# A change to a kernel

A Trainium2 kernel in raw Bass. Each change is traced through the code before it is run; then its result is given, and at the end why.

## The inputs

From the reference program:

~~~python
D_MODEL = 1024
BATCH = 1
SEQ = 2048
DEPTH = 1
EPS = 1e-6
HEAD_DIM = 64
GLA_HEADS = 4
GLA_DK = 48
GLA_DV = 96
GLA_WIDTH = GLA_HEADS * GLA_DV
GLA_GATE_RANK = 16
GLA_GATE_TEMP = 16.0
GLA_CHUNK = 64
LRU_WIDTH = 256
LRU_BLOCKS = 8
LRU_BLOCK = LRU_WIDTH // LRU_BLOCKS
LRU_C = 8.0
LRU_CONV = 4
SWA_HEADS = 6
SWA_WIDTH = SWA_HEADS * HEAD_DIM
DILATED_PATTERNS = ((128, 1), (512, 4), (2048, 16))
SWA_BLOCK = 128
ROPE_THETA = 500000.0
ROPE_DIM = HEAD_DIM // 4
MIX_WIDTH = GLA_WIDTH + LRU_WIDTH + SWA_WIDTH
FFN_DIM = 2816
FFN_CONV = 3
IN_SPLITS = (GLA_HEADS * GLA_DK, GLA_HEADS * GLA_DK, GLA_WIDTH, GLA_WIDTH, GLA_GATE_RANK,
             LRU_WIDTH, LRU_WIDTH, SWA_WIDTH, SWA_WIDTH, SWA_WIDTH)
IN_COLS = sum(IN_SPLITS)
kernel_name = 'hymba_style_gla_rglru_dilated_swa_trunk'
_drawn_inputs = setup_inputs
def setup_inputs(seed: int = 0) -> dict:
    key = jax.random.key(seed)
    ks = jax.random.split(key, 22)
    a0 = jax.random.uniform(ks[12], (DEPTH, LRU_WIDTH), jnp.float32, minval=0.9, maxval=0.999)
    a_base = a0 ** (1.0 / LRU_C)
    lru_lambda = jnp.log(a_base) - jnp.log1p(-a_base)
    return {
        'x': jax.random.normal(ks[0], (BATCH, SEQ, D_MODEL), jnp.float32),
        'norm_mix': _gain(ks[1], (DEPTH, D_MODEL)),
        'w_in': _normal(ks[2], (DEPTH, D_MODEL, IN_COLS), D_MODEL ** -0.5),
        'gla_w_gate': _normal(ks[3], (DEPTH, GLA_GATE_RANK, GLA_HEADS * GLA_DK), GLA_GATE_RANK ** -0.5),
        'gla_b_gate': _normal(ks[4], (DEPTH, GLA_HEADS * GLA_DK), 0.1),
        'gla_norm': _gain(ks[5], (DEPTH, GLA_DV)),
        'lru_conv_w': _normal(ks[6], (DEPTH, LRU_CONV, LRU_WIDTH), LRU_CONV ** -0.5),
        'lru_conv_b': _normal(ks[7], (DEPTH, LRU_WIDTH), 0.02),
        'lru_w_a': _normal(ks[8], (DEPTH, LRU_BLOCKS, LRU_BLOCK, LRU_BLOCK), LRU_BLOCK ** -0.5),
        'lru_b_a': _normal(ks[9], (DEPTH, LRU_WIDTH), 0.1),
        'lru_w_x': _normal(ks[10], (DEPTH, LRU_BLOCKS, LRU_BLOCK, LRU_BLOCK), LRU_BLOCK ** -0.5),
        'lru_b_x': _normal(ks[11], (DEPTH, LRU_WIDTH), 0.1),
        'lru_lambda': lru_lambda,
        'lru_norm': _gain(ks[13], (DEPTH, LRU_WIDTH)),
        'swa_norm': _gain(ks[14], (DEPTH, SWA_WIDTH)),
        'w_out': _normal(ks[15], (DEPTH, MIX_WIDTH, D_MODEL), MIX_WIDTH ** -0.5),
        'norm_ffn': _gain(ks[16], (DEPTH, D_MODEL)),
        'ffn_w_up': _normal(ks[17], (DEPTH, D_MODEL, 2 * FFN_DIM), D_MODEL ** -0.5),
        'ffn_conv_w': _normal(ks[18], (DEPTH, FFN_CONV, 2 * FFN_DIM), FFN_CONV ** -0.5),
        'ffn_conv_b': _normal(ks[19], (DEPTH, 2 * FFN_DIM), 0.02),
        'ffn_w_down': _normal(ks[20], (DEPTH, FFN_DIM, D_MODEL), FFN_DIM ** -0.5),
        'norm_final': _gain(ks[21], (D_MODEL,)),
    }
def setup_inputs(seed=0):
    import zlib
    import numpy as np
    out = dict(_drawn_inputs(seed))
    spreads = {}
    factors = {'gla_b_gate': 4.209, 'lru_b_a': 5.98, 'lru_b_x': 4.622, 'ffn_conv_b': 4.633}
    for name, (base, spread) in spreads.items():
        noise = np.random.default_rng([zlib.crc32(name.encode()), seed]).standard_normal(out[name].shape)
        drawn = base * np.exp(spread * noise) if base else spread * noise
        out[name] = __import__('jax').numpy.asarray(drawn.astype(out[name].dtype))
    for name, factor in factors.items():
        out[name] = (out[name] * factor).astype(out[name].dtype)
    return out
~~~

## The kernel

This version passes the check below. Parts that the changes do not touch are left out, as marked.

~~~python
from contextlib import ExitStack
import numpy as np
import concourse.bass as bass
# ... lines 4 to 10 stand in the diff
P = 128
D = 1024
KT = D // P
S = 2048
# ... lines 15 to 18 left out
TILES = 23
# ... lines 20 to 32 left out
def input_projection(nc, x_t, norm_gain, w_tiles, proj_t):
    with ExitStack() as ctx:
        used = []
        ctx.callback(free_semaphores, nc, used)
        def sb(name, shape, dt=F32):
            return ctx.enter_context(nc.sbuf_tensor("ip_" + name, shape, dt))
# ... lines 39 to 93 left out
        def _(sp):
# ... lines 95 to 109 left out
            def store_first(n):
                sp.wait_ge(bank_free, 8 + n + 1)
                sp.dma_start(proj_t[n % 2][:, blk(n // 2)], staged[:, n % 2, :]).then_inc(stored[n % 2], 16)
            def store_tile(t):
                for b in range(BLOCKS):
                    sp.wait_ge(bank_free, BLOCKS * t + (8 + b + 1))
                    sp.dma_start(proj_t[t][:, blk(b)], staged[:, b % 2, :]).then_inc(stored[b % 2], 16)
# ... lines 117 to 155 left out
        def _(act):
            def weights_high(t, p, multiplied):
# ... lines 158 to 160 left out
                act.activation(w_hi[:, p, :, :], w_raw[:, :, :], ACT.Copy).then_inc(w_hi_ready, 1)
            def high(b):
                if b == 0:
                    act.wait_ge(x_first_loaded, 16)
                for k in range(KT):
                    if k == (KT // 2 if b == 0 else 0):
                        act.wait_ge(x_loaded[b % 2], 16 * (b // 2 + 1))
                    act.activation(x_hi[:, k, blk(b)], x_in[:, b % 2, k, :], ACT.Copy).then_inc(hi_ready, 1)
# ... lines 169 to 174 left out
            def root(b):
                act.wait_ge(sum_done, b + 1)
                act.activation(rstd[:, blk(b)], banks[SUM_BANK[b]][:, :], ACT.Sqrt, bias=eps[:, :],
                               scale=1.0 / D).then_inc(std_ready, 1)
# ... lines 179 to 198 left out
        def _(dve):
# ... lines 200 to 215 left out
            def drain(n, bank, b, use):
                dve.wait_ge(product_done, n + 1)
                dve.wait_ge(stored[bank % 2], 16 * (use + 1))
                dve.tensor_tensor(staged[:, bank % 2, :], banks[bank][:, :], rstd[:, blk(b)], ALU.mult).then_inc(bank_free, 1)
# ... lines 220 to 245 left out
        def _(pe):
            pe.wait_ge(consts_ready, 2)
            def project(n, bank, p, b):
                pe.wait_ge(bank_free, n + 1)
                product(pe, banks[bank][:, :],
                        [w_hi[:, p, k, :] for k in range(KT)], [w_lo[:, p, k, :] for k in range(KT)],
                        [x_hi[:, k, blk(b)] for k in range(KT)], [x_lo[:, k, blk(b)] for k in range(KT)],
                        (x_ready,) if isinstance(n, int) and n == 0 else None).then_inc(product_done, 1)
# ... lines 254 to 284 left out
            with pe.Fori(0, TURNS) as i:
                tile(2 * i + 3, 1)
                tile(2 * i + 4, 0)
HEADS = 6
HD = 64
GROUPS = HEADS // 2
DILATIONS = (1, 4, 16)
SPAN = 128
PAIRED = 32
SINGLE = 16
OW = HD + 1
ROW = HEADS * (OW + 1)
NEG = HEADS * OW
def attention_blocks():
    for pat, dil in enumerate(DILATIONS):
# ... lines 300 to 306 stand in the diff
        def sb(name, shape, dt=F32):
            return ctx.enter_context(nc.sbuf_tensor("at_" + name, shape, dt))
        def sem(name):
            used.append(nc.alloc_semaphore("at_" + name))
            return used[-1]
# ... lines 312 to 336 stand in the diff
        q_in, k_in, v_in = sem("q_in"), sem("k_in"), sem("v_in")
        rotated = sem("rotated")
        times_cos = sem("times_cos")
        times_sin = sem("times_sin")
        roped = sem("roped")
        staged = sem("staged")
        q_staged = sem("q_staged")
        scores_ready = sem("scores_ready")
        max_ready = sem("max_ready")
        probs_ready = sem("probs_ready")
# ... lines 347 to 350 left out
        v_ready = sem("v_ready")
        o_done = sem("o_done")
        o_ready = sem("o_ready")
        stored = [sem(f"stored{i}") for i in range(2)]
        block = ctx.enter_context(nc.Block())
        blocks = list(attention_blocks())
        @block.sync
# ... lines 358 to 370 stand in the diff
                first = dil * SPAN * b + r
                rows = o_scratch[pat, first:first + dil * (SPAN - 1) + 1:dil, :]
                sp.wait_ge(o_ready, 2 * j + 6)
                sp.dma_start(rows, o_sb[:, j % 2, :]).then_inc(stored[j % 2], 16)
            for p in range(2):
                sp.wait_ge(stored[p], 16 * len(blocks) // 2)
# ... lines 377 to 382 stand in the diff
        def _(pool):
            pool.wait_ge(rope_in, 32)
            for a, loaded in enumerate((q_in, k_in)):
                pool.wait_ge(loaded, 16)
                with pool.Fori(0, BLOCKS // 2) as i:
# ... lines 388 to 394 left out
            for j, (pat, r, b) in enumerate(blocks):
                dil = DILATIONS[pat]
                first = dil * SPAN * b + r
# ... lines 398 to 400 left out
                if pat < 2:
                    prev = first - dil * SPAN if b else first
                    pool.tensor_copy(k_s[:, j % 2, :, 0:SPAN], tokens(1, prev, dil)).then_inc(staged, 1)
                    pool.tensor_copy(k_s[:, j % 2, :, SPAN:2 * SPAN], tokens(1, first, dil)).then_inc(staged, 1)
                else:
                    pool.tensor_copy(k_s[:, j % 2, :, 0:SPAN], tokens(1, first, dil)).then_inc(staged, 1)
                pool.tensor_copy(v_s[:, j % 2, :, :], tokens(2, first, dil)).then_inc(staged, 1)
        def staged_after(j, wide):
            return 3 * j + 3 if wide else 2 * j + (2 + PAIRED)
        @block.scalar
        def _(act):
            def neg_at(slot, hh, g):
                return neg[:, slot, 2 * g + hh:2 * g + hh + 1]
            def exps(j, slot, wide, g, fresh):
                width = (2 if wide else 1) * SPAN
                act.wait_ge(max_ready, GROUPS * j + (g + 1))
# ... lines 417 to 424 stand in the diff
                act.wait_ge(pt_done, GROUPS * j + 2)
                if not fresh:
                    act.wait_ge(o_done, j)
                act.activation(probs_t[:, 1, 0:n], t_bank[(slot + 1) % 2][:, 0:n], ACT.Copy).then_inc(pt_odd, 1)
# ... lines 429 to 437 stand in the diff
                    act.wait_ge(o_done, j)
# ... lines 439 to 445 stand in the diff
            for j in range(len(blocks)):
                wide = j < PAIRED
                if j == PAIRED:
                    turned_odd(j - 1, 1, True, False)
                for g in range(GROUPS):
                    exps(j, j % 2, wide, g, j == 0)
                    if g == 1 and j and j != PAIRED:
                        turned_odd(j - 1, 1 - j % 2, wide, j == 1)
                take_values(j)
                if j + 2 < len(blocks):
                    stage_queries(j + 2)
            turned_odd(PAIRED + SINGLE - 1, 1, False, False)
        @block.vector
        def _(dve):
            dve.sem_inc(o_ready, 4)
            dve.sem_inc(roped, 2)
            dve.sem_inc(times_sin, 2)
            for slot in range(2):
                dve.memset(v_tok[:, slot, :, :], 1.0).then_inc(v_ready, 1)
            dve.wait_ge(rope_in, 32)
            for a in range(2):
                with dve.Fori(0, BLOCKS // 2) as i:
                    for m in range(2 * GROUPS):
# ... lines 469 to 472 left out
                        dve.tensor_tensor(rope_s[:, m % 2, :], s_bank[m % 2][:, :], cos_sin[:, 1, at], ALU.mult).then_inc(times_sin, 1)
                        dve.wait_ge(times_sin, n + 3)
                        dve.wait_ge(times_cos, n + 1)
                        dve.tensor_tensor(qkv[:, a, m % GROUPS, at], rope_c[:, m % 2, :], rope_s[:, m % 2, :],
# ... lines 477 to 486 stand in the diff
                if not fresh:
                    dve.wait_ge(o_done, j)
                dve.tensor_copy(probs_t[:, g, 0:n], t_bank[(slot + g) % 2][:, 0:n]).then_inc(pt_even, 1)
            def take_sums(j, slot, uses):
# ... lines 491 to 497 stand in the diff
                for g in range(GROUPS):
                    if g == 0 and j:
                        dve.wait_ge(o_ready, 2 * j + 2)
                    maxima(j, slot, wide, g)
            def body(j, slot, wide, uses, last_fresh=False):
                if not last_fresh:
                    dve.wait_ge(o_ready, 2 * j + 2)
                maxima(j, slot, wide, 0)
                turned_even(j - 1, 1 - slot, wide, 0, last_fresh)
                maxima(j, slot, wide, 1)
                turned_even(j - 1, 1 - slot, wide, 2, last_fresh)
                maxima(j, slot, wide, 2)
                take_sums(j - 1, 1 - slot, uses)
            def finish(j, slot, wide):
                turned_even(j, slot, wide, 0, False)
# ... lines 513 to 531 stand in the diff
            pe.wait_ge(rope_in, 32)
            for a, loaded in enumerate((q_in, k_in)):
                pe.wait_ge(loaded, 16)
                with pe.Fori(0, BLOCKS // 2) as i:
                    for m in range(2 * GROUPS):
# ... lines 537 to 543 stand in the diff
                for g in range(GROUPS):
                    ins = pe.transpose(v_bank[:, g * SPAN:(g + 1) * SPAN], v_s[:, slot, g, :], idf[:, :])
                ins.then_inc(vt_done, 1)
            def scores(j, slot, wide, g, fresh):
# ... lines 548 to 566 stand in the diff
                if g == 2:
                    pe.wait_ge(pt_even, 2 * j + 1)
                elif not fresh:
                    pe.wait_ge(pt_odd, j) if g == 0 else pe.wait_ge(pt_even, 2 * j)
                for c in range(4 if wide else 2):
                    ins = pe.transpose(t_bank[(slot + g) % 2][:, c * SPAN:(c + 1) * SPAN],
                                       probs[:, g, c * SPAN:(c + 1) * SPAN], idf[:, :])
                ins.then_inc(pt_done, 1)
            def sums(j, slot, wide, g):
                if g == 1:
                    pe.wait_ge(pt_odd, j + 1)
                else:
# ... lines 579 to 588 stand in the diff
                    else:
                        ins = pe.matmul(out, probs_t[:, g, hh * SPAN:(hh + 1) * SPAN], v_tok[:, slot, h, :], start=True, stop=True)
                if g == GROUPS - 1:
                    ins.then_inc(o_done, 1)
            def body(j, slot, wide, last_fresh=False):
                scores(j, slot, wide, 0, False)
                turn_probs(j - 1, 1 - slot, wide, 0, last_fresh)
                scores(j, slot, wide, 1, False)
                turn_probs(j - 1, 1 - slot, wide, 1, last_fresh)
                sums(j - 1, 1 - slot, wide, 0)
                turn_probs(j - 1, 1 - slot, wide, 2, last_fresh)
                scores(j, slot, wide, 2, False)
                sums(j - 1, 1 - slot, wide, 1)
                turn_v(j, slot, wide)
                sums(j - 1, 1 - slot, wide, 2)
            def start(j, slot, wide, fresh):
                for g in range(GROUPS):
                    scores(j, slot, wide, g, fresh)
                turn_v(j, slot, wide)
            def finish(j, slot, wide):
                for g in range(GROUPS):
                    turn_probs(j, slot, wide, g, False)
                    if g:
                        sums(j, slot, wide, g - 1)
# ... lines 613 to 627 stand in the diff
DV = 96
GP = GH // 2
CH = 128
# ... lines 631 to 634 left out
AW = GH * DV
def gated_linear_attention(nc, proj_t, gate_w, gate_b, chunk_starts, causal, ident, norm_gain, mix_t):
    with ExitStack() as ctx:
        used = []
        ctx.callback(free_semaphores, nc, used)
        def sb(name, shape, dt=F32):
            return ctx.enter_context(nc.sbuf_tensor("gl_" + name, shape, dt))
# ... lines 642 to 651 left out
        keep = sb("keep", [P, 2, CH], mybir.dt.uint32)
        idf = sb("idf", [P, P])
# ... lines 654 to 670 left out
        v_tok = sb("v_tok", [P, 2, AW])
# ... lines 672 to 680 left out
        def bank(name):
            return ctx.enter_context(nc.psum_tensor("gl_bank_" + name, [P, NB], F32))
        z_bank, v_bank, k_bank, st_bank = bank("z"), bank("v"), bank("k"), bank("st")
        s_bank = [bank(f"s{i}") for i in range(2)]
        o_bank = [bank(f"o{i}") for i in range(2)]
        consts_in = sem("consts_in")
# ... lines 687 to 704 left out
        o_ready = sem("o_ready")
# ... lines 706 to 721 left out
        def _(sp):
            def load(n, p):
                at = bass.ds(n * NB, NB)
                sp.dma_start(low_rank[:, p, :], proj_t[T_AQ, GLR_ROW:GLR_ROW + RANK, at]).then_inc(low_rank_loaded[p], 16)
                sp.dma_start(q_in[:, p, :, :], proj_t[T_AQ:T_AQ + 2, :, at].rearrange("g p s -> p g s")).then_inc(loaded[p], 16)
                sp.dma_start(k_in[:, p, :, :], proj_t[T_AK:T_AK + 2, :, at].rearrange("g p s -> p g s")).then_inc(loaded[p], 16)
                sp.dma_start(v_in[:, p, :, :], proj_t[T_AV:T_AV + 3, :, at].rearrange("g p s -> p g s")).then_inc(loaded[p], 16)
            for dst, src in ((w_gate[:, :, :], gate_w), (b_gate[:, :], gate_b), (starts[:, :], chunk_starts),
                             (keep[:, :, :], causal), (idf[:, :], ident), (gain[:, :], norm_gain)):
                sp.dma_start(dst, src).then_inc(consts_in, 16)
# ... lines 732 to 734 left out
            sp.dma_start(gate_r[:, :, :], proj_t[T_AR:T_AR + 3].rearrange("g p s -> p g s")).then_inc(r_loaded, 16)
# ... lines 736 to 745 left out
        def _(pe):
            pe.wait_ge(consts_in, 16 * 6)
# ... lines 748 to 762 left out
            def inner(c, chunk, p):
                if c:
                    pe.wait_ge(scores_ready, c)
                for h in range(GH):
                    m, b = h // 2, h % 2
                    rows = slice(64 * b, 64 * b + DK)
# ... lines 769 to 785 left out
            def output(c, chunk, p):
                pe.wait_ge(scores_ready, c + 1)
                if c:
                    pe.wait_ge(o_ready, c)
# ... lines 790 to 820 left out
        def _(act):
            act.wait_ge(consts_in, 16 * 6)
            def gate(n):
                for m in range(GP):
# ... lines 825 to 828 left out
                    act.activation(z[:, m, :], z_bank[:, :], ACT.Identity, bias=b_gate[:, m:m + 1]).then_inc(z_copied, 1)
# ... lines 830 to 832 left out
                act.activation(z_abs[:, :, :], z_abs[:, :, :], ACT.Exp, scale=-1.0).then_inc(act_step, 1)
                act.wait_ge(act_step, 2 * n + 1)
                act.activation(z_abs[:, :, :], z_abs[:, :, :], ACT.Ln, bias=1.0).then_inc(act_step, 1)
            def exps(n):
# ... lines 837 to 841 left out
                act.activation(e_cum[:, n % 2, :, :], cum[:, :, :], ACT.Exp, scale=1.0 / TEMP).then_inc(exps_ready, 1)
                act.wait_ge(dve_step, PRE * n + 5)
                act.activation(e_mid[:, :, :], to_mid[:, :, :], ACT.Exp, scale=1.0 / TEMP).then_inc(exps_ready, 1)
                act.activation(e_mid_inv[:, :, :], to_mid[:, :, :], ACT.Exp, scale=-1.0 / TEMP).then_inc(exps_ready, 1)
                act.wait_ge(dve_step, PRE * n + 8)
                act.activation(to_end[:, :, :], to_end[:, :, :], ACT.Exp, scale=1.0 / TEMP).then_inc(exps_ready, 1)
                act.activation(to_border[:, :, :], to_border[:, :, :], ACT.Exp, scale=1.0 / TEMP).then_inc(exps_ready, 1)
            def tokens(c):
                act.wait_ge(turned, c + 1)
                if c >= 2:
                    act.wait_ge(o_done, c - 1)
                act.activation(v_tok[:, c % 2, :], v_bank[:, 0:AW], ACT.Copy)
                act.activation(k_tok[:, c % 2, :, :], k_bank[:, 0:GP * P].rearrange("p (m k) -> p m k", m=GP), ACT.Copy
                               ).then_inc(tok_ready, 1)
# ... lines 856 to 897 left out
        def _(dve):
# ... lines 899 to 929 left out
            def factors(n, p):
# ... lines 931 to 934 left out
                scale = DK ** -0.5
# ... lines 936 to 950 left out
            def mask(c):
# ... lines 952 to 1011 left out
LTAPS = 4
C_TAP, C_BIAS, C_BA, C_BX, C_LAM, C_NORM = 0, 4, 5, 6, 7, 8
def recurrent_and_patterns(nc, proj_t, consts, gate_w, o_scratch, ident, swa_gain, mix_t):
    TURNS = S // (2 * P)
    PATS = len(DILATIONS)
    CW = HEADS * HD
    with ExitStack() as ctx:
        used = []
        ctx.callback(free_semaphores, nc, used)
        def sb(name, shape, dt=F32):
            return ctx.enter_context(nc.sbuf_tensor(name, shape, dt))
# ... lines 1023 to 1039 left out
        rows = sb("cb_rows", [P, 2, PATS, 2, ROW])
        neg = sb("cb_neg", [P, PATS, S // P, HEADS])
# ... lines 1042 to 1051 left out
        idf = sb("cb_idf", [P, P])
# ... lines 1053 to 1145 left out
        def _(dve):
# ... lines 1147 to 1150 left out
            def log_weights():
                dve.wait_ge(neg_in, 16 * PATS)
                dve.tensor_tensor(low[:, :, :], neg[:, 0, :, :], neg[:, 1, :, :], ALU.min).then_inc(prepared, 1)
                dve.wait_ge(prepared, 1)
                dve.tensor_tensor(low[:, :, :], low[:, :, :], neg[:, 2, :, :], ALU.min).then_inc(prepared, 1)
                dve.wait_ge(prepared, 2)
                for a in range(PATS):
                    dve.tensor_tensor(weight[:, a, :, :], low[:, :, :], neg[:, a, :, :], ALU.subtract).then_inc(prepared, 1)
# ... lines 1159 to 1179 left out
            def sum_squares(i):
                dve.wait_ge(squared, i + 1)
                dve.tensor_reduce(ss[:, 2 * i:2 * i + 2], o_squares[:, i % 2, :, :], AX.X, ALU.add).then_inc(summed, 1)
            def conv(m):
                dve.wait_ge(last_tap_ready, m + 1)
                dve.wait_ge(x_loaded[m], 16)
                for t in range(LTAPS - 1):
                    if t:
                        dve.wait_ge(conv_step, (LTAPS - 1) * m + t)
                    dve.scalar_tensor_tensor(out=xc[:, m, :], in0=x_in[:, m, t:t + S], scalar=c[:, m, t:t + 1], in1=xc[:, m, :],
                                             op0=ALU.mult, op1=ALU.add).then_inc(conv_step, 1)
            def softplus():
# ... lines 1192 to 1194 left out
                dve.tensor_tensor(sp8[:, :, 1:2], sp8[:, :, 1:2], sp8[:, :, 2:3], ALU.add).then_inc(small, 1)
# ... lines 1196 to 1203 left out
            def recurrence(m):
# ... lines 1205 to 1208 left out
                dve.tensor_tensor_scan(xc[:, m, :], r[:, m, :], root[:, m, :], 0.0, ALU.mult, ALU.add).then_inc(h_ready, 1)
# ... lines 1210 to 1274 left out
        def _(act):
            act.wait_ge(lr_consts_in, 32)
            for m in range(LT):
                act.wait_ge(x_loaded[m], 16)
                act.activation(xc[:, m, :], x_in[:, m, LTAPS - 1:], ACT.Identity, bias=c[:, m, C_BIAS:C_BIAS + 1],
                               scale=c[:, m, LTAPS - 1:LTAPS]).then_inc(last_tap_ready, 1)
            act.activation(sp8[:, :, 0:1], c[:, :, C_LAM:C_LAM + 1], ACT.Abs).then_inc(small_act, 1)
            act.wait_ge(small_act, 1)
            act.activation(sp8[:, :, 0:1], sp8[:, :, 0:1], ACT.Exp, scale=-1.0).then_inc(small_act, 1)
            act.wait_ge(small_act, 2)
            act.activation(sp8[:, :, 1:2], sp8[:, :, 0:1], ACT.Ln, bias=1.0).then_inc(small_act, 1)
            act.wait_ge(prepared, 2 + PATS)
            act.activation(weight[:, :, :, :], weight[:, :, :, :], ACT.Exp).then_inc(weight_ready, 1)
            for m in range(LT):
                for s, (dst, bias) in enumerate(((r, C_BA), (i_x, C_BX))):
                    for b in range(BLOCKS):
                        n = (LT * m + s) * BLOCKS + b
                        act.wait_ge(gates_done, n + 1)
                        act.activation(dst[:, m, blk(b)], lr_banks[n % 2][:, :], ACT.Sigmoid,
                                       bias=c[:, m, bias:bias + 1]).then_inc(gates_ready, 1)
            act.wait_ge(small, 4)
            act.wait_ge(gates_ready, 4 * BLOCKS)
            for m in range(LT):
                act.activation(root[:, m, :], r[:, m, :], ACT.Tanh, scale=sp8[:, m, 2:3]).then_inc(tanh_ready, 1)
            for m in range(LT):
                act.wait_ge(tanh_ready, m + 1)
                act.activation(r[:, m, :], r[:, m, :], ACT.Exp, scale=sp8[:, m, 3:4]).then_inc(a_ready, 1)
# ... lines 1302 to 1312 left out
            for b in range(BLOCKS):
                act.wait_ge(sums_done, b + 1)
                act.activation(lr_rstd[:, blk(b)], lr_banks[b % 2][:, :], ACT.Sqrt, bias=eps[:, :], scale=1.0 / LW).then_inc(lr_std_ready, 1)
            act.wait_ge(summed, TURNS)
            act.activation(cb_rstd[:, :], ss[:, :], ACT.Sqrt, bias=eps[:, :], scale=1.0 / CW).then_inc(cb_std_ready, 1)
            act.wait_ge(cb_consts_in, 32)
            for b in range(BLOCKS):
# ... lines 1320 to 1322 left out
                for g in range(GROUPS):
                    act.activation(out[:, b % 2, g, :], cb_banks[GROUPS * (b % 2) + g][:, :], ACT.Copy, scale=gain[:, g:g + 1]
                                   ).then_inc(cb_out_ready, 1)
        @block.tensor
        def _(pe):
# ... lines 1328 to 1346 left out
            for t in range(S // P):
                b = t // 4
                pe.wait_ge(o_n_ready, t + 1)
                if b >= 2 and t % 4 == 0:
                    pe.wait_ge(cb_out_ready, GROUPS * (b - 1))
                for g in range(GROUPS):
# ... lines 1353 to 1360 stand in the diff
    rope = np.zeros((P, 2, S), np.float32)
    rope[:, 0] = 1.0
    rotate = np.zeros((P, P), np.float32)
    for head in range(2):
        lo = slice(head * HD, head * HD + rot // 2)
        hi = slice(head * HD + rot // 2, head * HD + rot)
        rope[lo, 0] = rope[hi, 0] = np.cos(angle)
        rope[lo, 1] = rope[hi, 1] = np.sin(angle)
        for d in range(rot // 2):
            rotate[hi.start + d, lo.start + d] = -1.0
# ... lines 1371 to 1387 stand in the diff
HALVES = 2
HALF = S // HALVES
HB = HALF // NB
TAPS = 3
# ... lines 1392 to 1396 left out
def output_projection(nc, mix_t, x_t, w_slabs, norm_gain, rstd, x2_t, h_t, origin):
    with ExitStack() as ctx:
        used = []
        ctx.callback(free_semaphores, nc, used)
        def sb(name, shape, dt=F32):
            return ctx.enter_context(nc.sbuf_tensor("op_" + name, shape, dt))
# ... lines 1403 to 1497 left out
        def _(act):
            def weights_high(n):
                act.wait_ge(w_loaded[n % 2], 16 * (n // 2 + 1))
                act.activation(w_hi[:, :, n * 2 * P:(n + 1) * 2 * P], w_raw[:, n % 2, :, :], ACT.Copy).then_inc(w_hi_ready, 1)
            def high(b, ks):
                if b >= 2 and ks[0] == 0:
                    act.wait_ge(product_done, KT * (b - 1))
                for k in ks:
                    n = KT * b + k
                    act.wait_ge(mix_loaded[n % RING], 16 * (n // RING + 1))
                    act.activation(mix_hi[:, b % 2, k, :], mix_in[:, n % RING, :], ACT.Copy).then_inc(mix_hi_ready, 1)
# ... lines 1509 to 1515 left out
            def root(b):
                act.wait_ge(sum_done, b + 1)
                act.activation(rstd[:, blk(b)], sum_bank[:, :], ACT.Sqrt, bias=eps[:, :], scale=1.0 / D).then_inc(std_ready, 1)
# ... lines 1519 to 1547 left out
        def _(dve):
# ... lines 1549 to 1596 left out
            for b in range(BLOCKS):
                dve.wait_ge(x_loaded[b % 2], 16 * (b // 2 + 1))
                for m in range(KT):
# ... lines 1600 to 1604 left out
                    dve.tensor_tensor(at, banks[n % 4][:, :], at, ALU.add).then_inc(added, 1)
# ... lines 1606 to 1644 left out
def conv_ffn(nc, x2_t, h_t, slabs, w_down, conv, gains, rstd, a_t, x3_t, out_t, origin):
    with ExitStack() as ctx:
        used = []
        ctx.callback(free_semaphores, nc, used)
        def sb(name, shape, dt=F32):
            return ctx.enter_context(nc.sbuf_tensor("ff_" + name, shape, dt))
# ... lines 1651 to 1659 left out
        def placed(name, shape, offset, dt=F32):
# ... lines 1661 to 1696 left out
        consts_in = sem("consts_in")
# ... lines 1698 to 1741 left out
        X, Y, Z, SUM = (0, 5), (1, 6), (2, 7), (3, 4)
# ... lines 1743 to 1971 left out
        def _(act):
# ... lines 1973 to 2006 left out
            def tap(half, g, a):
# ... lines 2008 to 2013 left out
                act.activation(y[:, a, :], u[:, a, TAPS - 1:], ACT.Identity, bias=conv_all[:, g, a, TAPS:TAPS + 1],
                               scale=conv_all[:, g, a, TAPS - 1:TAPS]).then_inc(gate_tapped if a else val_tapped, 1)
# ... lines 2016 to 2103 left out
        def _(dve):
# ... lines 2105 to 2148 left out
            def convolve(half, g, a):
# ... lines 2150 to 2157 left out
                for s, t in enumerate((1, 0)):
                    if s:
                        dve.wait_ge(done, 2 * G + 1)
                    dve.scalar_tensor_tensor(out=y[:, a, :], in0=u[:, a, t:t + HALF], scalar=conv_all[:, g, a, t:t + 1], in1=y[:, a, :],
                                             op0=ALU.mult, op1=ALU.add).then_inc(done, 1)
# ... lines 2163 to 2173 left out
            def drain(half, p):
                dve.wait_ge(x2d_in, 16 * (2 * half + p + 1))
                for i in range(8):
# ... lines 2177 to 2179 left out
                    dve.tensor_tensor(at, banks[i][:, :], at, ALU.add).then_inc(drained, 1)
# ... lines 2181 to 2241 left out
        def _(pe):
            pe.wait_ge(consts_ready, 2)
            def multiply(half, m):
# ... lines 2245 to 2247 left out
                o, bank, first = {"A00": (B00, X, True), "S1": (T1, Y, True), "S2": (T2, X, False), "A01": (B10, Z, True),
# ... lines 2249 to 2252 left out
                if half and g < 2 and first:
                    pe.wait_ge(drained, 8 * 2 * half - 8 + bank[g] + 1)
# ... lines 2255 to 2273 left out
            def down(half, n):
# ... lines 2275 to 2277 left out
                for i in range(8):
                    b, o = i // OC, i % OC
                    if k == 0 and p == 0:
                        last = PAIRS * (half + 1) - 1
                        pe.wait_ge(moved, 4 * last + 3 if i == X[1] else 4 * last + 4 if i == Y[1] else 4 * last + 1)
# ... lines 2283 to 2286 left out
                    cols = slice(o * P, (o + 1) * P)
# ... lines 2288 to 2303 left out
def mixer_constants():
    starts = np.ones((P, NB), np.float32)
    starts[:, ::CH] = 0.0
    j = np.arange(P)[:, None]
    i = np.arange(CH)[None, :]
    return {"starts": starts, "causal": np.ascontiguousarray(np.broadcast_to((i >= j)[:, None, :], (P, 2, CH))).astype(np.uint32)}
def program(nc, t, out_t):
    proj_t = nc.dram_tensor("proj_t", [TILES, P, S], F32, kind="Internal").ap()
    o_scratch = nc.dram_tensor("o_scratch", [len(DILATIONS), S, ROW], F32, kind="Internal").ap()
    mix_t = nc.dram_tensor("mix_t", [KT, P, S], F32, kind="Internal").ap()
    x2_t = nc.dram_tensor("x2_t", [P, KT, S], F32, kind="Internal").ap()
    h_t = nc.dram_tensor("h_t", [7, P, KH, NB], F32, kind="Internal").ap()
    a_t = nc.dram_tensor("a_t", [PAIRS, P, S], F32, kind="Internal").ap()
    x3_t = nc.dram_tensor("x3_t", [P, OC, S], F32, kind="Internal").ap()
# ... lines 2318 to 2324 stand in the diff
        rstd = ctx.enter_context(nc.sbuf_tensor("ffn_rstd", [P, S], F32))
        output_projection(nc, mix_t, t["x_t"], t["w_out"], t["gains"][:, 0, :], rstd, x2_t, h_t, FFN_ORIGIN)
        conv_ffn(nc, x2_t, h_t, t["slabs"], t["w_down"], t["conv"], t["gains"], rstd, a_t, x3_t, out_t, FFN_ORIGIN)
def pad_heads(w):
    out = np.zeros(w.shape[:-1] + (GP * P,), np.float32)
# ... lines 2330 to 2332 left out
def kernel(**inputs):
    import concourse.bacc as bacc
    from concourse.bass_utils import run_bass_kernel_spmd as run
    a = {k: np.asarray(v) for k, v in inputs.items()}
    flat = np.ascontiguousarray
# ... lines 2338 to 2340 left out
    sizes = (GH * DK, GH * DK, AW, AW, RANK, LW, LW, HEADS * HD, HEADS * HD, HEADS * HD)
    aq, ak, av, ar, glr, bg, bi, cq, ck, cv = np.split(a["w_in"][0], np.cumsum(sizes)[:-1], axis=1)
    aq = pad_heads(aq)
    aq[:, GLR_ROW:GLR_ROW + RANK] = glr
    w = np.concatenate([aq, pad_heads(ak), av, ar, bg, bi, cq, ck, cv], axis=1)
# ... lines 2346 to 2348 left out
    arrays["gla_norm"] = per_channel(np.tile(a["gla_norm"][0], GH))
    per = [a["lru_conv_w"][0][t] for t in range(LTAPS)] + [a[n][0] for n in ("lru_conv_b", "lru_b_a", "lru_b_x", "lru_lambda", "lru_norm")]
    arrays["lru"] = flat(np.stack(per).reshape(C_NORM + 1, LT, P).transpose(2, 1, 0))
    lru_w = np.zeros((P, LT, 2, P), np.float32)
    bs = a["lru_w_a"].shape[-1]
    for s, name in enumerate(("lru_w_a", "lru_w_x")):
# ... lines 2355 to 2364 left out
    conv = np.concatenate([a["ffn_conv_w"][0], a["ffn_conv_b"]])
    arrays["conv"] = flat(conv.reshape(TAPS + 1, 2, PAIRS, P).transpose(3, 2, 1, 0))
    arrays["gains"] = flat(np.stack([per_channel(a["norm_ffn"][0]), per_channel(a["norm_final"])], axis=1))
# ... lines 2368 to 2370 left out
    tensors = {k: nc.dram_tensor("in_" + k, v.shape, mybir.dt.from_np(v.dtype), kind="ExternalInput").ap() for k, v in arrays.items()}
# ... lines 2372 to 2375 left out
~~~

## The check

Each version is built for the chip and then run in the instruction-level simulator with its race detector on. The run must end, and the outputs must be finite and agree with the reference within bounds. A version can fail by a data race, a semaphore race, a deadlock, NaN or inf, wrong values, a read of memory that it has not written, or a refusal by the build. The simulator fills memory that was never written with NaN and refuses most reads of bytes that still belong to an earlier tile. The race detector takes semaphore waits and drains, with what follows from them, as order. Queue order serves between TensorE's matmuls and transposes, except in the row-tile case below; on another engine it does not order a compute instruction's write after an earlier compute instruction's read, whatever the distance. It also counts as data races, when nothing orders them, two engines on one PSUM bank and 32-partition quadrant, reads included; two matmuls from different row tiles of one tiling mode into one bank and quadrant; and two Pool instructions in which different Q7 cores both read or both write the same 16 partitions, the cores being counted from each operand's start partition. A wait on an engine's compute instruction covers its earlier compute instructions. Most reads of SBUF or PSUM bytes last written under another tensor's name are refused, padding included.

## Change 1, to the kernel above

~~~diff
--- before.py
+++ after.py
@@ -4,7 +4,6 @@
 from concourse import mybir
 F32 = mybir.dt.float32
 F32R = mybir.dt.float32r
-BF16 = mybir.dt.bfloat16
 ALU = mybir.AluOpType
 ACT = mybir.ActivationFunctionType
 AX = mybir.AxisListType
@@ -300,7 +299,7 @@
         for r in range(dil):
             for b in range(S // dil // SPAN):
                 yield pat, r, b
-def dilated_attention(nc, proj_t, rope, rotate, masks, ident, ident_bf, head_scales, o_scratch):
+def dilated_attention(nc, proj_t, rope, rotate, masks, ident, o_scratch):
     with ExitStack() as ctx:
         used = []
         ctx.callback(free_semaphores, nc, used)
@@ -312,25 +311,24 @@
         qkv = sb("qkv", [P, 3, GROUPS, S])
         cos_sin = sb("cos_sin", [P, 2, S])
         rot_w = sb("rot_w", [P, P])
-        mask = sb("mask", [P, PAIRED, 2 * SPAN], BF16)
+        mask = sb("mask", [P, 2, 2 * SPAN])
         idf = sb("idf", [P, P])
-        head_scale = sb("head_scale", [P, 2])
-        idb = sb("idb", [P, P], BF16)
         rope_c = sb("rope_c", [P, 2, NB])
         rope_s = sb("rope_s", [P, 2, NB])
-        q_s = sb("q_s", [P, 2, GROUPS, 2, SPAN])
+        q_s = sb("q_s", [P, 2, GROUPS, SPAN])
         k_s = sb("k_s", [P, 2, GROUPS, 2 * SPAN])
         v_s = sb("v_s", [P, 2, GROUPS, SPAN])
         v_tok = sb("v_tok", [P, 2, HEADS, OW])
+        masked = sb("masked", [P, GROUPS, 2, 2 * SPAN])
         probs = sb("probs", [P, GROUPS, 4 * SPAN])
         probs_t = sb("probs_t", [P, GROUPS, 4 * SPAN])
         neg = sb("neg", [P, 2, HEADS])
         o_sb = sb("o_sb", [P, 2, ROW])
         def bank(name):
             return ctx.enter_context(nc.psum_tensor("at_" + name, [P, NB], F32))
-        s_bank = [bank(f"s{i}") for i in range(GROUPS)]
+        s_bank = [bank(f"s{i}") for i in range(4)]
         t_bank = [bank(f"t{i}") for i in range(2)]
-        o_bank = [bank(f"o{i}") for i in range(2)]
+        o_bank = bank("o")
         v_bank = bank("v")
         consts_in = sem("consts_in")
         rope_in = sem("rope_in")
@@ -358,13 +356,11 @@
         def _(sp):
             sp.dma_start(rot_w[:, :], rotate).then_inc(rope_in, 16)
             sp.dma_start(cos_sin[:, :, :], rope).then_inc(rope_in, 16)
-            sp.dma_start(head_scale[:, :], head_scales).then_inc(consts_in, 16)
             for a, (t, loaded) in enumerate([(T_CQ, q_in), (T_CK, k_in), (T_CV, v_in)]):
                 if a:
                     sp.wait_ge((q_in, k_in)[a - 1], 16)
                 sp.dma_start(qkv[:, a, :, :], proj_t[t:t + GROUPS].rearrange("g p s -> p g s")).then_inc(loaded, 16)
             sp.dma_start(idf[:, :], ident).then_inc(consts_in, 16)
-            sp.dma_start(idb[:, :], ident_bf).then_inc(consts_in, 16)
             sp.dma_start(mask[:, :, :], masks).then_inc(consts_in, 16)
             for j, (pat, r, b) in enumerate(blocks):
                 dil = DILATIONS[pat]
@@ -377,6 +373,8 @@
         UNITS = GROUPS * BLOCKS
         def unit_at(i, m):
             return bass.ds(i * (2 * NB) + m // GROUPS * NB, NB)
+        def score_at(j, g, hh, width):
+            return s_bank[2 * ((GROUPS * j + g) % 2) + hh][:, 0:width]
         def tokens(a, start, dil):
             return qkv[:, a, :, start:start + dil * (SPAN - 1) + 1:dil]
         @block.gpsimd
@@ -417,8 +415,8 @@
                 if not fresh:
                     act.wait_ge(pt_done, GROUPS * j + (g - 2))
                 for hh in range(2):
-                    ins = act.activation(probs[:, g, hh * width:(hh + 1) * width], s_bank[g][:, hh * width:(hh + 1) * width],
-                                         ACT.Exp, bias=neg_at(slot, hh, g))
+                    ins = act.activation(probs[:, g, hh * width:(hh + 1) * width], masked[:, g, hh, 0:width],
+                                         ACT.Exp, bias=neg_at(slot, hh, g), scale=-1.0)
                 ins.then_inc(probs_ready, 1)
             def turned_odd(j, slot, wide, fresh):
                 n = (4 if wide else 2) * SPAN
@@ -429,9 +427,8 @@
             def stage_queries(j):
                 pat, r, b = blocks[j]
                 dil = DILATIONS[pat]
-                for hh in range(2):
-                    act.activation(q_s[:, j % 2, :, hh, :], tokens(0, dil * SPAN * b + r, dil), ACT.Copy,
-                                   scale=head_scale[:, hh:hh + 1]).then_inc(q_staged, 1)
+                act.activation(q_s[:, j % 2, :, :], tokens(0, dil * SPAN * b + r, dil), ACT.Copy,
+                               scale=-HD ** -0.5).then_inc(q_staged, 1)
             def take_values(j):
                 act.wait_ge(vt_done, j + 1)
                 if j:
@@ -439,7 +436,6 @@
                 act.activation(v_tok[:, j % 2, :, 0:HD], v_bank[:, 0:HEADS * HD].rearrange("p (h d) -> p h d", h=HEADS),
                                ACT.Copy).then_inc(v_ready, 1)
             act.wait_ge(v_ready, 2)
-            act.wait_ge(consts_in, 16 * 4)
             act.wait_ge(roped, 2 + 2 * UNITS)
             stage_queries(0)
             stage_queries(1)
@@ -477,10 +473,14 @@
                                           ALU.add).then_inc(roped, 1)
             def maxima(j, slot, wide, g):
                 width = (2 if wide else 1) * SPAN
+                at = mask[:, min(blocks[j][2], 1), :] if wide else mask[:, 0, SPAN:]
                 dve.wait_ge(scores_ready, GROUPS * j + (g + 1))
-                dve.tensor_reduce(neg[:, slot, 2 * g:2 * g + 2],
-                                  s_bank[g][:, 0:2 * width].rearrange("p (h k) -> p h k", h=2), AX.X, ALU.max,
-                                  negate=True).then_inc(max_ready, 1)
+                if j:
+                    dve.wait_ge(probs_ready, GROUPS * (j - 1) + (g + 1))
+                for hh in range(2):
+                    ins = dve.tensor_tensor_reduce(masked[:, g, hh, 0:width], score_at(j, g, hh, width), at, 1.0, 0.0, ALU.add, ALU.min,
+                                                   accum_out=neg[:, slot, 2 * g + hh:2 * g + hh + 1])
+                ins.then_inc(max_ready, 1)
             def turned_even(j, slot, wide, g, fresh):
                 n = (4 if wide else 2) * SPAN
                 dve.wait_ge(pt_done, GROUPS * j + (g + 1))
@@ -491,7 +491,7 @@
                 if uses is not None:
                     dve.wait_ge(stored[slot], uses)
                 dve.wait_ge(o_done, j + 1)
-                dve.tensor_copy(o_sb[:, slot, 0:NEG], o_bank[slot][:, 0:NEG]).then_inc(o_ready, 1)
+                dve.tensor_copy(o_sb[:, slot, 0:NEG], o_bank[:, 0:NEG]).then_inc(o_ready, 1)
                 dve.wait_ge(max_ready, GROUPS * (j + 1))
                 dve.tensor_copy(o_sb[:, slot, NEG:ROW], neg[:, slot, :]).then_inc(o_ready, 1)
             def start(j, slot, wide):
@@ -513,19 +513,14 @@
                 turned_even(j, slot, wide, 2, False)
                 take_sums(j, slot, 16 * (j // 2))
             dve.wait_ge(v_ready, 2)
+            dve.wait_ge(consts_in, 16 * 2)
             start(0, 0, True)
-            body(1, 1, True, None, True)
-            body(2, 0, True, None)
-            body(3, 1, True, 16)
-            with dve.Fori(0, PAIRED // 2 - 2) as i:
-                body(2 * i + 4, 0, True, 16 * (i + 1))
-                body(2 * i + 5, 1, True, 16 * (i + 2))
+            for j in range(1, PAIRED):
+                body(j, j % 2, True, 16 * ((j - 1) // 2) if j > 2 else None, j == 1)
             finish(PAIRED - 1, 1, True)
             start(PAIRED, 0, False)
-            body(PAIRED + 1, 1, False, 16 * (PAIRED // 2))
-            with dve.Fori(0, SINGLE // 2 - 1) as i:
-                body(2 * i + (PAIRED + 2), 0, False, 16 * (i + PAIRED // 2))
-                body(2 * i + (PAIRED + 3), 1, False, 16 * (i + (PAIRED // 2 + 1)))
+            for j in range(PAIRED + 1, PAIRED + SINGLE):
+                body(j, j % 2, False, 16 * ((j - 1) // 2))
             finish(PAIRED + SINGLE - 1, 1, False)
         @block.tensor
         def _(pe):
@@ -537,7 +532,7 @@
                         pe.wait_ge(times_sin, UNITS * a + 2 * GROUPS * i + (m + 1))
                         pe.matmul(s_bank[m % 2][:, :], rot_w[:, :], qkv[:, a, m % GROUPS, unit_at(i, m)],
                                   start=True, stop=True).then_inc(rotated, 1)
-            pe.wait_ge(consts_in, 16 * 4)
+            pe.wait_ge(consts_in, 16 * 2)
             pe.wait_ge(times_sin, 2 + 2 * UNITS)
             def turn_v(j, slot, wide):
                 pe.wait_ge(v_ready, j + 2)
@@ -548,19 +543,12 @@
                 width = (2 if wide else 1) * SPAN
                 if g == 0:
                     pe.wait_ge(staged, staged_after(j, wide))
-                    pe.wait_ge(q_staged, 2 * j + 2)
-                if not fresh:
-                    pe.wait_ge(probs_ready, GROUPS * j + (g - 2))
-                if wide:
-                    at = mask[:, bass.ds(j, 1), :] if not isinstance(j, int) else mask[:, j:j + 1, :]
-                else:
-                    at = mask[:, 1:2, SPAN:2 * SPAN]
+                    pe.wait_ge(q_staged, j + 1)
+                if GROUPS * j + g >= 2:
+                    pe.wait_ge(max_ready, GROUPS * j + g - 1)
                 for hh in range(2):
-                    pe.matmul(s_bank[g][:, hh * width:(hh + 1) * width], idb[:, :], at.rearrange("p o k -> p (o k)"),
-                              start=(hh == 0), stop=False, skip_group_check=True)
-                for hh in range(2):
-                    ins = pe.matmul(s_bank[g][:, hh * width:(hh + 1) * width], q_s[:, slot, g, hh, :],
-                                    k_s[:, slot, g, 0:width], start=False, stop=(hh == 1), skip_group_check=True)
+                    rows = slice(HD * hh, HD * (hh + 1))
+                    ins = pe.matmul(score_at(j, g, hh, width), q_s[rows, slot, g, :], k_s[rows, slot, g, 0:width], start=True, stop=True)
                 ins.then_inc(scores_ready, 1)
             def turn_probs(j, slot, wide, g, fresh):
                 pe.wait_ge(probs_ready, GROUPS * j + (g + 1))
@@ -579,10 +567,10 @@
                     pe.wait_ge(pt_even, 2 * j + (1 if g == 0 else 2))
                 if g == 0:
                     pe.wait_ge(v_ready, j + 3)
-                    pe.wait_ge(o_ready, 2 * j + 1)
+                    pe.wait_ge(o_ready, 2 * j + 3)
                 for hh in range(2):
                     h = 2 * g + hh
-                    out = o_bank[slot][:, h * OW:(h + 1) * OW]
+                    out = o_bank[:, h * OW:(h + 1) * OW]
                     if wide:
                         pe.matmul(out, probs_t[:, g, 2 * hh * SPAN:(2 * hh + 1) * SPAN], v_tok[:, 1 - slot, h, :], start=True, stop=False)
                         ins = pe.matmul(out, probs_t[:, g, (2 * hh + 1) * SPAN:(2 * hh + 2) * SPAN], v_tok[:, slot, h, :], start=False, stop=True)
@@ -613,15 +601,13 @@
                 sums(j, slot, wide, GROUPS - 1)
             start(0, 0, True, True)
             body(1, 1, True, True)
-            with pe.Fori(0, PAIRED // 2 - 1) as i:
-                body(2 * i + 2, 0, True)
-                body(2 * i + 3, 1, True)
+            for j in range(2, PAIRED):
+                body(j, j % 2, True)
             finish(PAIRED - 1, 1, True)
             start(PAIRED, 0, False, False)
             body(PAIRED + 1, 1, False)
-            with pe.Fori(0, SINGLE // 2 - 1) as i:
-                body(2 * i + (PAIRED + 2), 0, False)
-                body(2 * i + (PAIRED + 3), 1, False)
+            for j in range(PAIRED + 2, PAIRED + SINGLE):
+                body(j, j % 2, False)
             finish(PAIRED + SINGLE - 1, 1, False)
 GH = 4
 DK = 48
@@ -1353,8 +1339,6 @@
                     ins = pe.transpose(cb_banks[GROUPS * (b % 2) + g][:, (t % 4) * P:(t % 4 + 1) * P], o_n[:, t % 4, g * P:(g + 1) * P], idf[:, :])
                 ins.then_inc(turned, 1)
 def shape_constants():
-    def bf16_bits(v):
-        return (np.ascontiguousarray(v).view(np.uint32) >> 16).astype(np.uint16)
     rot = HD // 4
     inv = (np.float32(500000.0) ** (-np.arange(0, rot, 2, dtype=np.float32) / np.float32(rot))).astype(np.float32)
     angle = np.arange(S, dtype=np.float32)[None, :] * inv[:, None]
@@ -1371,17 +1355,11 @@
             rotate[lo.start + d, hi.start + d] = 1.0
     q = np.arange(SPAN)[:, None]
     k = np.arange(SPAN)[None, :]
-    masks = np.zeros((P, PAIRED, 2 * SPAN), np.float32)
-    for j, (pat, r, b) in enumerate(attention_blocks()):
-        if j < PAIRED:
-            masks[:, j, :SPAN] = np.where((k >= q) & (b > 0), 0.0, -1e30)
-            masks[:, j, SPAN:] = np.where(k <= q, 0.0, -1e30)
-    ident = np.eye(P, dtype=np.float32)
-    head_scales = np.zeros((P, 2), np.float32)
-    for head in range(2):
-        head_scales[head * HD:(head + 1) * HD, head] = HD ** -0.5
-    return {"head_scales": head_scales, "rope": rope, "rotate": rotate, "masks": bf16_bits(masks), "ident": ident,
-            "ident_bf": bf16_bits(ident)}
+    masks = np.zeros((P, 2, 2 * SPAN), np.float32)
+    for later in range(2):
+        masks[:, later, :SPAN] = np.where((k >= q) & (later > 0), 0.0, 1e30)
+        masks[:, later, SPAN:] = np.where(k <= q, 0.0, 1e30)
+    return {"rope": rope, "rotate": rotate, "masks": masks, "ident": np.eye(P, dtype=np.float32)}
 FFN = 2816
 PAIRS = FFN // P
 OUT_SLABS = KT // 2
@@ -2318,7 +2296,7 @@
     with ExitStack() as ctx:
         ctx.enter_context(nc.sbuf_tensor("pad_to_1k", [P, 224], F32))
         input_projection(nc, t["x_t"], t["norm_mix"], t["w_in"], proj_t)
-        dilated_attention(nc, proj_t, t["rope"], t["rotate"], t["masks"].bitcast(BF16), t["ident"], t["ident_bf"].bitcast(BF16), t["head_scales"], o_scratch)
+        dilated_attention(nc, proj_t, t["rope"], t["rotate"], t["masks"], t["ident"], o_scratch)
         gated_linear_attention(nc, proj_t, t["gla_w_gate"], t["gla_b_gate"], t["starts"], t["causal"], t["ident"], t["gla_norm"], mix_t)
         recurrent_and_patterns(nc, proj_t, t["lru"], t["lru_w"], o_scratch, t["ident"], t["swa_norm"], mix_t)
     with ExitStack() as ctx:
~~~

### Trace

1. Hunks in order.
- `BF16` goes. `dilated_attention` loses `ident_bf` and `head_scales`.
- SBUF: `mask` becomes fp32 [P,2,256]. `head_scale` and `idb` go, `q_s` loses its head axis, and `masked` [P,3,2,256] is new.
- PSUM: `s_bank` 3→4, `o_bank` 2→1.
- SP drops two `consts_in` DMAs. `score_at` is new.
- ACT: exps read `masked` with scale -1, there is one query copy per block, and the `consts_in` wait goes.
- DVE: `maxima` becomes two `tensor_tensor_reduce` with a `probs_ready` wait. It waits `consts_in` 32, and its loops are unrolled.
- PE: `consts_in` wait is 32. Scores are two K=64 matmuls behind `max_ready`. Sums wait `o_ready` 2j+3 on one bank. Loops are unrolled.
- Host constants and the call follow.

2. Space. PSUM holds 4 score + 2 `t` + 1 `o` + 1 `v` = 8 banks, exactly the eight that exist. SBUF bytes per partition: `mask` 16384→2048, `q_s` 6144→3072, `masked` +6144, and `idb` and `head_scale` gone. The net is smaller.

3. Constants. `consts_in` now gets 16 from `idf` and 16 from `mask`, and PE and DVE both wait for 32, the full sum. Does ACT still read a loaded constant? Its copies use the immediate `scale=-HD ** -0.5`, and exps use `masked` and `neg`, so the dropped wait guards nothing printed. `rot_w` and `cos_sin` stay behind `rope_in` 32.

4. Arithmetic. q is scaled by -1/8, so the bank holds -s. The reduce forms -s + mask with mask 0 or +1e30, then takes the minimum, giving -max(s). ACT computes exp(-masked + neg) = exp(s - max), and a masked column gives exp(about -1e30) = 0. What if the 0.0 scalar seeds the minimum? Then `neg` = -max(0, max s). The same `neg` goes to `o_sb` and later weights the patterns, so the combination stays consistent; scores of ordinary size do not underflow.

5. Mask choice. `min(blocks[j][2], 1)` is 0 for b=0, whose first half is all 1e30, and 1 otherwise, whose first half is k >= q. At j=16 (pattern 1, r=0, b=0) it gives 0. Single blocks take `mask[:, 0, SPAN:]`, the causal half, width 128. The diagonal is always open, so no row is empty. For j=0, `v_tok[:, 1]` holds the memset 1.0, so zero probabilities multiply finite data.

6. Operand legality. The reduce has one PSUM input (scores) and one SBUF input (mask), within the one-PSUM-input rule. Its output and `neg` are fp32 SBUF. The matmul operands both start at partition 0 or both at 64, each with K=64 and N of 256 or 128, inside one bank. The Trainium skill does not say how the builder spells this reduce; the argument order reads out, in0, in1, scale, scalar, op0, op1.

7. Row tiles. Can the row-0 and row-64 matmuls meet in one bank? `s_bank[2 * ((GROUPS * j + g) % 2) + hh]` sends hh=0 only to banks 0 and 2, and hh=1 only to 1 and 3. They never meet. The Trainium skill's tensor engine page says matmuls complete in program order, so the increment on hh=1 covers hh=0. The earlier rope matmuls used banks 0 and 1, and PE waits `times_sin` 2+2*UNITS, after DVE's last read of them.

8. Score bank reuse. Let n=3j+g. Scores n overwrites the pair of n-2 and waits `max_ready` n-1.
- n=0,1: no wait, no earlier score user.
- n=2: waits 1, so maxima 0 is done.
- n=30 (j=10): waits 29, so maxima 28 is done.
- n=96 (j=32): waits 95.
- n=143: waits 142.

While DVE reads n-1, PE writes the other pair. ACT no longer reads score banks.

9. `masked` and `neg` reuse. `maxima(j, g)` waits `probs_ready` 3(j-1)+g+1, the increment of exps(j-1,g), the last reader of `masked[:, g]`. That also covers ACT's read of `neg` at j-2. DVE's own read of `neg[:, slot]` in `take_sums(j-2)` needs more than queue order: `o_ready` starts at 4 and gains 2 per block, so after it the value is 2j+2. `body` waits exactly `2 * j + 2`. At j=2 this is 6, and at j=32 `start` waits 66. At j=1 slot 1 is fresh. ACT reads `masked` after `max_ready` n+1, and the width read is the width written, also after the switch to 128.

10. Queries. `q_staged` gains one per block and scores wait `j + 1`: 1 at j=0, 2 at j=1, 48 at j=47. Can `stage_queries(j+2)` overwrite slot j%2 too soon? It follows `take_values(j)`, which waits `vt_done` j+1, and `turn_v(j)` comes after all three scores of j in both PE `start` and `body`. The overwrite is ordered. The Pool waits before k staging are left out; the matmuls that read `k_s` still precede `scores_ready` and `vt_done`.

11. Single output bank. `sums(j, 0)` waits `o_ready` 2j+3. The first copy of `take_sums(j-1)` brings 4+2(j-1)+1 = 2j+3, precisely the copy out of `o_bank`. For j=0, 3 is met by the initial 4. At j=47 the wait is 97. DVE reads only after `o_done` j+1, so PE and DVE never share this bank. Each head closes its accumulation group before the next head's `start=True`, so cleared bits harm nothing.

12. Store counts. `take_sums(2)` in body 3 waits stored[0] 16; body 4, slot 1, waits 16; body 5 waits 32; `finish(31)` waits 240, fifteen odd stores; body 33 waits 256; body 34 waits 256; `finish(47)` waits 368. Each equals the earlier stores of that slot.

13. Cycle search. In PE body(j), `sums(j-1,0)` needs `take_sums(j-2)`, at the end of DVE body(j-1). That needs scores(j-1,2), `turn_probs(j-2,2)` and `sums(j-2,2)`, all issued in PE body(j-1). Scores(j,1) needs `maxima(j-1,2)`, which needs exps(j-2,2); ACT needs `pt_done` 3(j-2) for it, already issued. Scores(j,2) needs `maxima(j,0)`, which waits `o_ready` 2j+2 from `take_sums(j-2)` and exps(j-1,0), both behind earlier PE work. At the switch, PE `finish(31)` needs `o_ready` 65 from `take_sums(30)` in DVE body(31); then scores(32,2) needs 97 maxima, and DVE `start(32)` supplies the 97th after its own `finish(31)`. No cycle appears.

14. Semaphore meaning. `max_ready`, `probs_ready` and `q_staged` each have one producing engine, in order. The new waits compare with that engine's own count, so no other increment can meet them.

15. Weighing. No fault was found on the printed lines. Residual doubt lies with left-out Pool waits and the builder's handling of the reduce. The riskiest new access is PE rewriting a score pair while DVE reduces; `pe.wait_ge(max_ready, GROUPS * j + g - 1)` closes it. The single `o_bank` is closed by `2 * j + 3`. A pass is expected.

Verdict before the run: it passes the check (chance of passing: 86 in 100).

### Result

The version passed the check. It also gave the right result on a Trainium2 chip.

## Why change 1 passed

A near version failed with a data race:

~~~text
PsumBankConflict: PSUM bank conflict (core 0): DVE READ(at_s0) and the earlier PE WRITE(at_s0) both use PSUM bank 0, partitions 0-31, and nothing orders them: the earlier instruction is PE instruction #2243 and engine DVE is only synchronized with PE instructions through #2242.
Prior Instruction I-4254 :  PE Matmult out=[dt.float32@at_s0_set+256:[[512, 128], [1, 256]]] in=[dt.float32@at_k_s_set+256:[[1536, 64], [1, 256]], dt.float32@at_q_s_set+128:[[768, 64], [1, 128]]] start_tensor_calc=True stop_tensor_calc=True tile_size=(64, 128) tile_position=(0, 0) 
[cut]
~~~

From that version to this one (the hunks that bear on the fault; 5 others are left out):

~~~diff
--- before.py
+++ after.py
@@ -374,6 +374,6 @@
         def unit_at(i, m):
             return bass.ds(i * (2 * NB) + m // GROUPS * NB, NB)
-        def score_at(g, hh, width):
-            return s_bank[2 * hh + g // 2][:, g % 2 * 2 * SPAN:g % 2 * 2 * SPAN + width]
+        def score_at(j, g, hh, width):
+            return s_bank[2 * ((GROUPS * j + g) % 2) + hh][:, 0:width]
         def tokens(a, start, dil):
             return qkv[:, a, :, start:start + dil * (SPAN - 1) + 1:dil]
@@ -479,5 +479,5 @@
                     dve.wait_ge(probs_ready, GROUPS * (j - 1) + (g + 1))
                 for hh in range(2):
-                    ins = dve.tensor_tensor_reduce(masked[:, g, hh, 0:width], score_at(g, hh, width), at, 1.0, 0.0, ALU.add, ALU.min,
+                    ins = dve.tensor_tensor_reduce(masked[:, g, hh, 0:width], score_at(j, g, hh, width), at, 1.0, 0.0, ALU.add, ALU.min,
                                                    accum_out=neg[:, slot, 2 * g + hh:2 * g + hh + 1])
                 ins.then_inc(max_ready, 1)
@@ -545,9 +545,9 @@
                     pe.wait_ge(staged, staged_after(j, wide))
                     pe.wait_ge(q_staged, j + 1)
-                if not fresh:
-                    pe.wait_ge(max_ready, GROUPS * j + (g - 2))
+                if GROUPS * j + g >= 2:
+                    pe.wait_ge(max_ready, GROUPS * j + g - 1)
                 for hh in range(2):
                     rows = slice(HD * hh, HD * (hh + 1))
-                    ins = pe.matmul(score_at(g, hh, width), q_s[rows, slot, g, :], k_s[rows, slot, g, 0:width], start=True, stop=True)
+                    ins = pe.matmul(score_at(j, g, hh, width), q_s[rows, slot, g, :], k_s[rows, slot, g, 0:width], start=True, stop=True)
                 ins.then_inc(scores_ready, 1)
             def turn_probs(j, slot, wide, g, fresh):
~~~

The easiest break is PE writing new scores into a PSUM bank that DVE is still reducing. Two lines prevent it. `return s_bank[2 * ((GROUPS * j + g) % 2) + hh][:, 0:width]` gives consecutive score groups different bank pairs. `pe.wait_ge(max_ready, GROUPS * j + g - 1)` holds group n = 3j+g until maxima n-2, the last reader of that pair, is done.

The near version used `s_bank[2 * hh + g // 2]`, so g=0 and g=1 shared `at_s0` for hh=0. Its wait, `GROUPS * j + (g - 2)` and skipped when fresh, never covered maxima (j,0) before scores (j,1). The message names a PE write at `at_s0_set+256`, with `at_k_s_set+256` and `at_q_s_set+128`. That is slot 0, g=1, hh=0, most likely j=0. The DVE read is likely maxima g=0, synchronized only through #2242. Disjoint columns do not help, because the message and the PSUM page both count bank and 32-partition quadrant.

The fourth score bank (`s_bank` goes from 3 to 4) is paid for by giving up one of the two `o_bank`s, and the one left is guarded by `pe.wait_ge(o_ready, 2 * j + 3)`: initial 4, plus 2(j-1), plus the first copy of `take_sums(j-1)`. That wait passed in the simulator and the result was right on the chip. The near version on a chip: not run.

The trace in hindsight. The forecast was right. Step 8 decided it: for n=2, 30, 96 and 143 the waits recount to 1, 29, 95 and 142, each covering maxima n-2, while maxima n-1 reads the other pair. Step 11 closes the single output bank: 5 at j=1, 97 at j=47. Step 6 left the builder's reduce form open, and step 4 allowed for a possible 0.0 seed. The build and the values settle that the form is accepted and the result right, though not whether 0.0 acts as a seed. Steps 10 and 15 rested on left-out Pool waits, which the pass covers for the checker.

To carry over. When matmul outputs are repacked into shared PSUM banks, list for each write the last reader of any column of that bank, not only of its own columns, and check that the write's wait count reaches that reader.
